# A change to a kernel

A Trainium2 kernel in raw Bass. Each change is traced through the code before it is run; then its result is given, and at the end why.

## The inputs

From the reference program:

~~~python
D_MODEL = 1024
BATCH = 1
SEQ = 256
DEPTH = 2
PLE_DIM = 256
DIFF_HEADS = 8
DIFF_HEAD_DIM = 64
DIFF_V_DIM = 2 * DIFF_HEAD_DIM
MLA_HEADS = 8
MLA_Q_RANK = 384
MLA_KV_RANK = 256
MLA_NOPE_DIM = 64
MLA_ROPE_DIM = 32
MLA_V_DIM = 64
ROPE_THETA = 10000.0
REL_BUCKETS = 32
REL_MAX_DIST = 128
DENSE_FF = 2816
N_EXPERTS = 8
TOP_K = 2
EXPERT_FF = 3584
EXPERT_BLOCK = 128
Q_BLOCK = 128
EPS = 1e-5
DEEPNORM_ALPHA = (2.0 * DEPTH) ** 0.25
DEEPNORM_BETA = (8.0 * DEPTH) ** -0.25
N_DENSE = (DEPTH + 1) // 2
N_MOE = DEPTH // 2
DIFF_Q_COLS = DIFF_HEADS * 2 * DIFF_HEAD_DIM
DIFF_K_COLS = DIFF_HEADS * 2 * DIFF_HEAD_DIM
DIFF_V_COLS = DIFF_HEADS * DIFF_V_DIM
GATE_COLS = 2 * D_MODEL
IN_SIZES = (DIFF_Q_COLS, DIFF_K_COLS, DIFF_V_COLS, MLA_Q_RANK, MLA_KV_RANK, MLA_ROPE_DIM, GATE_COLS)
IN_SPLIT_IDX = [sum(IN_SIZES[:j + 1]) for j in range(len(IN_SIZES) - 1)]
IN_COLS = sum(IN_SIZES)
GRID_W = 64
EPS_2 = 1e-6
A_HEADS = 8
A_KV_HEADS = 2
A_HEAD_DIM = 64
A_BLOCK = 128
def setup_inputs(seed=0):
    out = dict(first_inputs(seed))
    for name, value in second_inputs(seed + 1).items():
        if name != "x":
            out[name + "_2"] = value
    return out
def setup_inputs(seed=0):
    import zlib
    import numpy as np
    out = dict(_drawn_inputs(seed))
    spreads = {}
    factors = {'b_gate': 4.847,
     'diff_subln_g': 3.43,
     'mla_q_norm_g': 4.995,
     'mla_kv_norm_g': 7.088,
     'q_norm_g_2': 8.0,
     'k_norm_g_2': 8.0}
    for name, (base, spread) in spreads.items():
        noise = np.random.default_rng([zlib.crc32(name.encode()), seed]).standard_normal(out[name].shape)
        drawn = base * np.exp(spread * noise) if base else spread * noise
        out[name] = jnp.asarray(drawn.astype(out[name].dtype))
    for name, factor in factors.items():
        out[name] = (out[name] * factor).astype(out[name].dtype)
    return out
~~~

## The kernel

This version passes the check below. Parts that the changes do not touch are left out, as marked.

~~~python
import math
from contextlib import ExitStack
from dataclasses import dataclass
import concourse.bass as bass
from concourse import mybir
from concourse.alu_op_type import AluOpType as ALU
F32 = mybir.dt.float32
F32R = mybir.dt.float32r
I32 = mybir.dt.int32
I16 = mybir.dt.int16
ACT = mybir.ActivationFunctionType
AX = mybir.AxisListType
ALPHA = 4.0 ** 0.25
NEG = -1.0e30
NRAW = 5
NHL = 3
AHEAD = 2
NLOAD = 8
# ... lines 19 to 25 stand in the diff
        return self.same
    def same(self, *a, **k):
        return self
# ... lines 29 to 37 left out
    def up(self, name, *keys, by=1):
        if name not in self.sems:
            self.sems[name] = self.new(name)
        self.n[name] = self.n.get(name, 0) + by
        for key in keys:
            self.found[key] = (self.sems[name], self.n[name])
        return self.sems[name], by
    def at(self, *key):
        if self.known is None:
            return None, 0
        return self.known[key]
    def counted(self):
        self.known, self.found, self.n = self.found, {}, {}
class Memory:
    def __init__(self, nc, ctx):
        self.nc, self.serial = nc, 0
        t = lambda name, shape, dt=F32, c=ctx, side=None: self.new(name, shape, dt, c, side)
        hl = lambda name, shape, c, side=None: (self.new(name + "h", shape, F32R, c, side),
                                                self.new(name + "l", shape, F32R, c, side))
        self.ps = [ctx.enter_context(nc.psum_tensor(f"ps{i}", [128, 1024], F32)) for i in range(4)]
# ... lines 58 to 61 left out
        self.xT = hl("xT", [128, 8, 256], ctx, "right")
# ... lines 63 to 73 left out
    def first(self, t, hl, c):
# ... lines 75 to 77 left out
        with ExitStack() as c0:
# ... lines 79 to 81 left out
            with ExitStack() as c1:
# ... lines 83 to 103 left out
                self.obT = hl("obT", [128, 4, 256], c1)
                self.lq, self.sg = t("lq", [128, 4, 64], F32, c1), t("sg", [128, 128], F32, c1)
                self.w, self.wT = t("w", [128, 2, 384], F32, c1), t("wT", [128, 2, 384], F32, c1)
                t("apart", [128, 160], F32, c1)
                self.s = t("s", [128, 2, 2, 384], F32, c1)
                self.mx, self.sm = t("mx", [128, 2, 4], F32, c1), t("sm", [128, 2, 4], F32, c1)
            gap = t("gap", [128, 4, 2, 512], F32, c0, "right")
            self.m = t("m", [128, 2, 1024], F32, c0)
            self.oaT, self.mT = hl("oaT", [128, 8, 256], c0), hl("mT", [128, 8, 256], c0)
            self.lg, self.lb = t("lg", [128, 1024], F32, c0), t("lb", [128, 1024], F32, c0)
# ... lines 114 to 124 stand in the diff
            self.qr, self.kk = t("qr", [128, 2, 768], F32, c), t("kk", [128, 2, 8, 96], F32, c)
            with ExitStack() as c2:
                self.gq, self.gk = t("gq", [128, 384], F32, c2), t("gk", [128, 256], F32, c2)
                self.cqT, self.ckT = hl("cqT", [128, 3, 256], c2, "right"), hl("ckT", [128, 2, 256], c2, "right")
            self.qTm, self.kTm = t("qTm", [96, 8, 256], F32, cm, "right"), t("kTm", [96, 8, 256], F32, cm, "right")
# ... lines 130 to 138 stand in the diff
            with ExitStack() as c1:
                self.lgt, self.rv = t("lgt", [128, 2, 8], F32, c1), t("rv", [128, 8], F32, c1)
                self.ky, self.oh = t("ky", [128, 2, 8], F32, c1), t("oh", [128, 2, 2, 8], F32, c1)
                self.mm, self.kx = t("mm", [128, 2, 2], F32, c1), t("kx", [128, 2], F32, c1)
                self.g12, self.tri = t("g12", [128, 3, 2], F32, c1), t("tri", [128, 2, 128], F32, c1)
            with ExitStack() as c1:
                self.fg1, self.fb1 = t("fg", [128, 1024], F32, c1), t("fb", [128, 1024], F32, c1)
# ... lines 146 to 151 stand in the diff
            self.gm, self.odn = t("gm", [128, 4, 2, 512], F32, c0), t("odn", [128, 2, 8, 64], F32, c0)
            with ExitStack() as c1:
                self.bd = t("bd", [128, 2, 32], F32, c1)
                self.qkv = t("qkv", [128, 3, 2, 512], F32, c1)
                self.mk, self.ng = t("mk", [128, 16, 64], F32, c1), t("ng", [128, 64], F32, c1)
                with ExitStack() as c2:
                    self.grid(t, hl, c2)
                with ExitStack() as c2:
                    self.delta(t, c2)
            self.md, self.obT3 = t("md", [128, 2, 1024], F32, c0), hl("obT2", [128, 4, 256], c0)
# ... lines 162 to 188 left out
        self.S = [[t(f"S{d}{k}", [128, 4, 64], F32, c) for k in range(2)] for d in range(2)]
# ... lines 190 to 199 left out
        self.split = None
# ... lines 201 to 204 left out
class Plan:
    def __init__(self, a, m, lead=True):
        self.a, self.m, self.slot, self.gemms, self.order = a, m, {}, {}, []
# ... lines 208 to 214 left out
        held = set(JOINT.values())
        for step in self.order:
            late = step[0] in ("ln", "rms", "out") and step[1] in held
            if step[0] == "u":
                self.unit[step[1:]] = len(self.units)
# ... lines 220 to 226 stand in the diff
    def mixer(self, i):
        a, m = self.a, self.m
        W = a["w_in"][i]
        xt = [("xT", "x0", 4)] if i == 0 else [("xT", "f0", 1)]
        job = []
        for nm, n0 in (("q", 0), ("k", 1024)):
            for cb in range(2):
                job += self.gemm((nm, i, cb), "qkv", m.xT, W, "b", 8, n0 + 512 * cb, 512, xt)
        for cb in range(2):
            job += self.gemm(("v", i, cb), "qkv", m.xT, W, "a", 8, 2048 + 512 * cb, 512, xt)
        o = self.order
        far, bias = lambda *n: [("far", k) for k in n], lambda *n: [("bias", k) for k in n]
        cq = self.gemm(("cq", i), "mla", m.xT, W, "a", 8, 3072, 384, xt)
        ck = self.gemm(("ck", i), "mla", m.xT, W, "a", 8, 3456, 288, xt)
        uq = self.gemm(("uq", i, 0), "mla", m.cqT, a["w_uq"][i], "a", 3, 0, 512, [("cqT", i)])
        uq += self.gemm(("uq", i, 1), "mla", m.cqT, a["w_uq"][i], "a", 3, 512, 256, [("cqT", i)])
        ukv = self.gemm(("ukv", i, 0), "mla", m.ckT, a["w_ukv"][i], "a", 2, 0, 512, [("ckT", i)])
# ... lines 244 to 272 left out
        for cb in (2, 3, 0, 1):
            job += self.gemm(("g", i, cb), "gate", m.xT, W, "a", 8, 3744 + 512 * cb, 512, xt)
        for cb in range(2):
# ... lines 276 to 292 left out
        for cb in range(2):
            o += self.gemm(("bd", i, cb), "merge", m.oaT, a["w_branch_diff"][i], "a", 8, 512 * cb, 512,
                           [("oaT", i, 0), ("oaT", i, 4)])
        o += [("mT", i, 0), ("mT", i, 1)]
# ... lines 297 to 307 stand in the diff
            for cb in range(2):
# ... lines 309 to 327 stand in the diff
            o += [("gains",)] if ex == 7 else []
            o += [("begin", ex), ("turn", ex)]
            for cb in range(7):
                o += self.gemm(("e1", ex, cb), "moe", m.xT, W1, "m", 8, 512 * cb, 512, xg)
                if cb > 0:
                    o += [("across", ex, cb - 1)]
                o += self.gemm(("e3", ex, cb), "moe", m.xT, W3, "m", 8, 512 * cb, 512, xg)
                if cb == 5 and ex < 7:
                    o += [("select", ex + 1)]
            if ex < 7:
                o += [("gather", ex + 1)]
            o += [("across", ex, 6)]
            for cb in range(2):
                o += self.gemm(("e2", ex, cb), "moe", m.hTe, W2, "m", 28, 512 * cb, 512,
                               [("hTe", ex, c) for c in range(7)])
                if cb == 1:
                    o += [("scatter", ex, 0)]
            o += [("scatter", ex, 1), ("finish", ex)]
    def mixer2(self, l):
        a, m, o = self.a, self.m, self.order
        W = a["w_in_2"][l]
        o += [("rms", f"n{l}")]
        xt = [("xT", f"n{l}", 1)]
# ... lines 351 to 354 left out
        bd = self.gemm(("bd2", l), "conv", m.xT, W, "a", 8, 2304, 32, xt)
# ... lines 356 to 365 left out
        oat = [self.gemm(("oat", l, cb), "gate", m.oaT2, a["w_o_attn_2"][l], "a", 4, 512 * cb, 512, [("obT2", l)])
# ... lines 367 to 376 left out
        for cb in range(2):
            o += self.gemm(("od", l, cb), "merge2", m.obT3, a["w_o_dn_2"][l], "a", 4, 512 * cb, 512, [("odT", l)])
        o += [("mdT", l, 0), ("mdT", l, 1)]
        for cb in range(2):
# ... lines 381 to 405 left out
    def ffn2(self, l):
        a, m, o = self.a, self.m, self.order
        o += [("rms", f"f2{l}"), ("fstart", l)]
        xt = [("xT", f"f2{l}", 1)]
        for cb in range(6):
# ... lines 411 to 414 left out
        dn = [self.gemm(("dn", l, cb), "ffn2", m.hT2, a["w_down_2"][l], "a", 22, 512 * cb, 512, need) for cb in range(2)]
# ... lines 416 to 418 left out
class Engine:
    def __init__(self, k, e):
        self.e, self.p, self.m, self.a, self.c = e, k.plan, k.m, k.a, k.counts
        self.at = k.counts.at
        self.prev, self.next_unit, self.tiles = None, 0, 2
    def up(self, name, *keys):
        sem, by = self.c.up(name, *keys)
        self.prev = (sem, self.c.n[name])
        return sem, by
    def psum(self, *key):
        return self.m.ps[self.p.slot[key]]
# ... lines 430 to 445 left out
    def more(self):
        self.ahead(min(self.p.end[self.j] + 1 + AHEAD, len(self.p.units)))
# ... lines 448 to 470 left out
class Tensor(Engine):
# ... lines 472 to 489 left out
    def do(self, step):
        what, a = step[0], step[1:]
# ... lines 492 to 536 left out
        elif what == "mT":
            self.e.wait_ge(*self.at("m", *a))
            self.turned("merge", self.m.m, ("mT",) + a, 4 * a[1], 4)
# ... lines 540 to 545 stand in the diff
        elif what == "route":
            self.route()
        elif what == "gather":
            self.gather(*a)
# ... lines 550 to 569 left out
        elif what in ("dd", "de", "kq", "gram", "qkT", "t0", "lq", "lu", "du", "s1", "s2"):
# ... lines 571 to 585 left out
        ps, (xh, xl) = self.psum(*g), G.x
# ... lines 587 to 603 left out
    def unit(self, g, j):
# ... lines 605 to 614 left out
        ps = self.psum(*g)
        if len(G.needs) == len(G.units):
            self.e.wait_ge(*self.at(*G.needs[j]))
        elif j == 0 and G.split:
            self.e.wait_ge(*self.at("xT", G.split, 0))
# ... lines 620 to 632 left out
        else:
            for t in reversed(range(self.tiles)) if G.form == "m" else range(2):
                c = slice(t * 128, t * 128 + 128)
                if j == 0 and t == 1 and G.split:
                    self.normed(G.split, 1)
                    self.e.wait_ge(*self.at("xT", G.split, 1))
# ... lines 639 to 647 left out
        ps = self.fill(key, key)
# ... lines 649 to 654 left out
    def normed(self, tag, t):
        if tag[0] == "n" or tag[0:2] == "f2":
            self.e.wait_ge(*self.at("rms", tag, t))
            self.tile("ln", self.m.hrm, tag, t)
        elif tag != "f1":
            self.e.wait_ge(*self.at("ln", tag, t))
            self.tile("ln", self.m.x, tag, t)
    def tile(self, stage, src, tag, t):
        ps = self.fill(("xT", tag, t), ("xT", tag, t))
        for k in range(8):
            ins = self.e.transpose(ps[:, k * 128:k * 128 + 128], src[:, t, k * 128:k * 128 + 128], self.m.ident[:, :])
        ins.then_inc(*self.up("turned_" + stage, ("full", "xT", tag, t)))
    def heads(self, stage, src, key, h0, hc, dk):
        ps = self.fill(key, key)
# ... lines 669 to 675 left out
        ps = self.fill(key, ("bias", i))
# ... lines 677 to 689 left out
        e, m, ps = self.e, self.m, self.psum("far", i)
# ... lines 691 to 709 left out
        ps = self.fill(("ms", i, hp), ("ms", i, hp))
# ... lines 711 to 719 left out
        ps = self.fill(key, key)
# ... lines 721 to 727 left out
        ps = self.fill(("mp", i, hp), ("ob", i, hp))
# ... lines 729 to 741 left out
        ps = self.fill(("ds", i, h), ("ds", i, h))
# ... lines 743 to 750 left out
        ps = self.fill(("dv", i, h), ("oa", i, h))
# ... lines 752 to 758 left out
        ps = self.psum("dv", i, h)
# ... lines 760 to 768 left out
    def route(self):
        e, m = self.e, self.m
        ps = self.fill(("pos",), ("cnt",))
        e.wait_ge(*self.at("mask"))
        e.wait_ge(*self.at("ld", "tri"))
        e.matmul(ps[:, 0:8], m.tri[:, 0, :], m.mask[:, 0, :], start=True, stop=True)
        e.matmul(ps[:, 8:16], m.tri[:, 1, :], m.mask[:, 0, :], start=True, stop=False)
        e.matmul(ps[:, 8:16], m.tri[:, 0, :], m.mask[:, 1, :], start=False, stop=True)
        e.matmul(ps[0:1, 16:24], m.tri[:, 1, 0:1], m.mask[:, 0, :], start=True, stop=False)
        ins = e.matmul(ps[0:1, 16:24], m.tri[:, 1, 0:1], m.mask[:, 1, :], start=False, stop=True)
        ins.then_inc(*self.up("mm_route", ("full", "pos")))
        e.wait_ge(*self.at("cnt"))
        self.count = [e.value_load(m.cnt[0:1, ex:ex + 1], min_val=0, max_val=256) for ex in range(8)]
    def gather(self, ex):
# ... lines 783 to 796 left out
        ps = self.fill(("turn", ex), ("selgT", ex))
# ... lines 798 to 802 left out
    def across(self, ex, cb):
        e, m = self.e, self.m
        ps = self.fill(("ac", ex, cb), ("hTe", ex, cb))
        e.wait_ge(*self.at("ev", "e3", ex, cb))
# ... lines 807 to 811 left out
    def scatter(self, ex, cb):
        e, m = self.e, self.m
        ps = self.fill(("sc", ex, cb), ("y", ex, cb))
        e.wait_ge(*self.at("selgT", ex))
        e.wait_ge(*self.at("ev", "e2", ex, cb))
# ... lines 817 to 824 left out
        ps = self.fill(key, key)
# ... lines 826 to 833 left out
        ps = self.fill(("gTq", l), ("gTq", l))
# ... lines 835 to 840 left out
        ps = self.fill(("gTk", l), ("gTk", l))
# ... lines 842 to 850 left out
        ps = self.fill(("gs", l, hp), ("gs", l, hp))
# ... lines 852 to 859 left out
        ps = self.fill(("gp", l, hp), ("ob2", l, hp))
# ... lines 861 to 870 left out
        if what in ("dd", "de", "kq", "gram", "qkT"):
# ... lines 872 to 876 left out
    def delta_front(self, what, l, t=0, d=0):
# ... lines 878 to 933 left out
    def delta_inverse(self, what, *a):
# ... lines 935 to 937 left out
        W, Q, R = m.W[d], m.Q[d], m.R[d]
# ... lines 939 to 978 left out
        S = m.S[d][(2 * step + n) % 2]
        before = (l, step, d, 0) if n else (l, 0, d, 1)
# ... lines 981 to 992 left out
        ps = self.fill(("s2",) + K4, ("od",) + K4)
# ... lines 994 to 1004 left out
        ps = self.fill(key, free)
# ... lines 1006 to 1009 left out
def bands(ps, n=2):
    return ps[:, :].rearrange("p (t n) -> p t n", t=n)
def halves(x_):
    return x_.rearrange("p (r a n) -> p a r n", r=4, a=2)
class Scalar(Engine):
# ... lines 1015 to 1022 left out
    def high(self, stage, key, src, dst):
        self.e.wait_ge(*self.at("full", *key))
        self.e.activation(dst, src, ACT.Copy).then_inc(*self.up("hi_" + stage, ("hiT",) + key))
# ... lines 1026 to 1032 left out
    def do(self, step):
        e, m, what, a = self.e, self.m, step[0], step[1:]
# ... lines 1035 to 1099 left out
        elif what == "route":
# ... lines 1101 to 1104 left out
            e.activation(m.xs[0][:, :, :], m.x[:, :, :], ACT.Copy).then_inc(*self.up("a_route", ("xsh",)))
# ... lines 1106 to 1126 left out
        elif what == "ctr":
            e.wait_ge(*self.at("full", "ctr", *a))
            e.activation(m.qkv[:, a[1]], bands(self.psum("ctr", *a)), ACT.Copy).then_inc(*self.up("a_conv", ("ctr",) + a))
# ... lines 1130 to 1147 left out
        elif what in ("dd", "de", "kq", "qkT", "t0", "lq", "du"):
# ... lines 1149 to 1153 left out
        elif what == "mdT":
            self.high("merge2", ("mdT",) + a, bands(self.psum("mdT", *a), 4), m.mT2[0][:, 4 * a[1]:4 * a[1] + 4, :])
        elif what == "fend":
# ... lines 1157 to 1163 stand in the diff
                e.activation(m.hT[0][:, 4 * cb:4 * cb + n, :],
                             m.tmp[:, 0:2 * G.w].rearrange("p (k n) -> p k n", n=256), ACT.Copy) \
                    .then_inc(*self.up("hi_ffn", ("hiT", "hT", cb)))
            return
        ps = self.psum(*g)
# ... lines 1169 to 1171 left out
        if nm in ("q", "k"):
            dst = m.qT if nm == "q" else m.kT
            e.activation(dst[:, 4 * g[2]:4 * g[2] + 4, :], bands(ps, 4), ACT.Copy).then_inc(*self.up("a_qkv", ("ev",) + g))
# ... lines 1175 to 1177 left out
        elif nm in ("cq", "ck"):
            dst = m.cq if nm == "cq" else m.ck
            e.activation(dst[:, :, :], bands(ps)[:, :, 0:G.w], ACT.Copy).then_inc(*self.up("a_latent", ("ev",) + g))
        elif nm == "uq":
            e.activation(m.qr[:, :, G.n0:G.n0 + G.w], bands(ps)[:, :, 0:G.w], ACT.Copy) \
                .then_inc(*self.up("a_latent", ("ev",) + g))
        elif nm == "ukv":
            cb = g[2]
            for t in range(2):
                pv = ps[:, t * 512:t * 512 + 512].rearrange("p (h n) -> p h n", h=4)
                e.activation(m.kk[:, t, 4 * cb:4 * cb + 4, 0:64], pv[:, :, 0:64], ACT.Copy)
                ins = e.activation(m.vm[:, t, 4 * cb:4 * cb + 4, :], pv[:, :, 64:128], ACT.Copy)
            ins.then_inc(*self.up("a_latent", ("ev",) + g))
        elif nm == "w1":
# ... lines 1192 to 1197 stand in the diff
            gE = m.gE if g[1] == 0 else m.gE1
            e.activation(gE[:, :, :], bands(ps), ACT.Sigmoid).then_inc(*self.up("a_ple", ("ev",) + g))
        elif nm == "rt":
            e.activation(m.lgt[:, :, :], bands(ps)[:, :, 0:8], ACT.Copy).then_inc(*self.up("a_route", ("ev",) + g))
# ... lines 1202 to 1212 left out
        elif nm == "dc":
            if g[2] == 2:
                e.wait_ge(*self.at("tap", g[1], 0))
            e.activation(m.cin[g[2] % 2][:, :, 2:258], bands(ps, 4), ACT.Copy).then_inc(*self.up("a_conv", ("ev",) + g))
# ... lines 1217 to 1220 left out
        elif nm == "gm":
            e.activation(m.gm[:, (g[2] + 2) % 4], bands(ps), ACT.Sigmoid).then_inc(*self.up("a_gate2", ("ev",) + g))
# ... lines 1223 to 1225 left out
        elif nm == "ka":
            pv = ps[:, :].rearrange("p (t h n) -> p t h n", t=2, n=64)
            e.activation(m.qk[:, :, 8:10, :], pv[:, :, 0:2, :], ACT.Copy)
            e.activation(m.va[:, :, :, :], pv[:, :, 2:4, :], ACT.Copy).then_inc(*self.up("a_grid", ("ev",) + g))
# ... lines 1230 to 1248 left out
    def beta(self, g, ps):
        e, m, l = self.e, self.m, g[1]
        e.activation(m.bd[:, :, :], bands(ps)[:, :, 0:32], ACT.Copy).then_inc(*self.up("a_beta", ("ev",) + g))
# ... lines 1252 to 1259 left out
        e.activation(m.bd[:, :, 0:16], m.bd[:, :, 0:16], ACT.Sigmoid).then_inc(*self.up("a_beta", ("beta", l)))
# ... lines 1261 to 1285 left out
    def rms(self, tag):
        l = int(tag[-1])
        g = ("dn", l - 1) if tag[0] == "n" else ("wo2", l)
        if tag == "n0":
            for t in range(2):
                self.e.wait_ge(*self.at("ln", "f1", t))
# ... lines 1292 to 1310 left out
    def delta(self, what, *a):
# ... lines 1312 to 1324 left out
        elif what == "de":
            e.wait_ge(*self.at("e1", *a))
            e.activation(m.E[d], m.E[d], ACT.Exp, scale=-1.0).then_inc(*self.up("a_delta", ("e2",) + a))
# ... lines 1328 to 1342 left out
    def copy(self, full, key, dst, o, n, parts=0):
# ... lines 1344 to 1347 left out
class Vector(Engine):
# ... lines 1349 to 1359 left out
    def rsqrt(self, key, dst, src, scale, eps, post=1.0):
        e = self.e
        e.wait_ge(*self.prev)
        e.tensor_scalar(dst, src, scale, eps, ALU.mult, ALU.add).then_inc(*self.up("d_root", ("rs",) + key))
# ... lines 1364 to 1368 left out
    def do(self, step):
        e, m, what, a = self.e, self.m, step[0], step[1:]
# ... lines 1371 to 1397 left out
        elif what == "ms":
# ... lines 1399 to 1401 left out
            e.scalar_tensor_tensor(m.sm_[:, b], bands(self.psum("ms", *a))[:, :, 0:384], 96.0 ** -0.5, mb, ALU.mult,
                                   ALU.add).then_inc(*self.up("d_mla", ("ms",) + a))
# ... lines 1404 to 1420 left out
        elif what == "mT":
            self.low("merge", ("mT",) + a, bands(self.psum("mT", *a), 4), m.mT,
# ... lines 1423 to 1433 stand in the diff
            self.select(a[0])
        elif what == "gather":
            for d0 in (0, 4):
                key = ("xg", a[0], 1, d0)
                e.wait_ge(*self.at("full", *key))
                e.tensor_copy(m.xT[1][:, d0:d0 + 4, :], bands(self.psum(*key), 4)).then_inc(*self.up("d_moe", key))
        elif what == "across":
            ex, cb = a
            n = 128 * self.tiles
            self.low("moe", ("hTe", ex, cb), bands(self.psum("ac", ex, cb), 4)[:, :, 0:n], m.hTe,
                     (ALL, slice(4 * cb, 4 * cb + 4), slice(0, n)))
        elif what == "scatter":
# ... lines 1446 to 1448 left out
            e.tensor_tensor(yy, yy, bands(self.psum("sc", *a)), ALU.add).then_inc(*self.up("d_moe", ("y",) + a))
# ... lines 1450 to 1453 left out
                self.add_tile(("dn", 1, 1), t)
# ... lines 1455 to 1487 left out
        elif what in ("dd", "de", "gram", "t0", "lu", "du"):
            self.delta(what, *a)
        elif what in ("s1", "s2"):
# ... lines 1491 to 1505 left out
    def tables(self):
# ... lines 1507 to 1523 left out
        e.tensor_tensor(n, n, lo, ALU.add).then_inc(*self.up("d_table"))
# ... lines 1525 to 1532 left out
    def put_bias(self, i):
        e, m, ps = self.e, self.m, self.psum("far", i)
# ... lines 1535 to 1545 left out
        e.tensor_tensor(dst, src, mask, ALU.add).then_inc(*self.up("d_bias", ("bias", i)))
    def angles(self):
# ... lines 1548 to 1560 left out
        c1, c2 = 6.28125, 0.0019350051879882812
# ... lines 1562 to 1572 left out
        e.tensor_scalar(m.r1[:, :, :], m.r1[:, :, :], math.pi / 2, None, ALU.add).then_inc(*self.up("d_angle"))
# ... lines 1574 to 1577 left out
        e.tensor_tensor(m.r1[:, :, :], m.r1[:, :, :], m.kc[:, :, :], ALU.add).then_inc(*self.up("d_angle"))
        e.wait_ge(*self.prev)
        e.tensor_scalar(m.r1[:, :, :], m.r1[:, :, :], pi, -pi, ALU.min, ALU.max).then_inc(*self.up("d_angle", ("angle2",)))
    def latent_norm(self, i):
        e, m = self.e, self.m
        e.wait_ge(*self.at("ev", "ck", i))
        for nm, dst, n, g, gn, o in (("cq", m.cq, 384, m.gq, "gq", 0), ("ck", m.ck, 256, m.gk, "gk", 2)):
            sq, x_ = m.qr[:, :, 0:n], dst[:, :, 0:n]
            e.tensor_tensor(sq, x_, x_, ALU.mult).then_inc(*self.up("d_latent"))
# ... lines 1587 to 1595 left out
    def rope(self, i):
        e, m = self.e, self.m
        e.wait_ge(*self.at("ev", "ukv", i, 1))
# ... lines 1599 to 1601 left out
        for t in range(2):
            for src, nh in ((q4[:, t, :, 64:96], 8), (m.ck[:, t, 256:288].unsqueeze(1), 1)):
# ... lines 1604 to 1613 left out
                e.tensor_tensor(x2, r[2], r[3], ALU.add).then_inc(*self.up("d_rope"))
# ... lines 1615 to 1671 left out
    def diff_norm(self, i):
# ... lines 1673 to 1682 left out
        e.tensor_tensor(o16, o16, r.unsqueeze(2).broadcast_to([128, 16, 128]), ALU.mult).then_inc(*self.up("d_diff"))
        e.wait_ge(*self.prev)
        e.wait_ge(*self.at("ld", "sg", i))
        e.tensor_tensor(o16, o16, m.sg[:, :].unsqueeze(1).broadcast_to([128, 16, 128]), ALU.mult) \
            .then_inc(*self.up("d_diff", ("dnorm", i)))
    def layernorm(self, tag):
        e, m, x, i = self.e, self.m, self.m.x, int(tag[1])
        y = {"m": m.x, "f0": m.y0, "f1": m.y1}[tag if tag[0] == "f" else "m"]
        g, b, gn, bn = {"m": (m.lg, m.lb, "lg", "lb"), "f0": (m.fg, m.fb, "fg", "fb"),
                        "f1": (m.fg1, m.fb1, "fg", "fb")}[tag if tag[0] == "f" else "m"]
        e.wait_ge(*self.prev)
        for t in range(2):
# ... lines 1695 to 1702 stand in the diff
            e.bn_aggr(m.mv[:, t, :], m.stat[:, t, :]).then_inc(*self.up("d_ln"))
            e.wait_ge(*self.prev)
            e.tensor_scalar(r, m.mv[:, t, 1:2], 1.0, 1e-5, ALU.mult, ALU.add).then_inc(*self.up("d_root", ("rs", "ln", tag, t)))
# ... lines 1706 to 1708 left out
            elif tag != "f1":
                self.tile_low(tag, 0)
            e.scalar_tensor_tensor(y[:, t, :], y[:, t, :], m.mv[:, t, 0:1], g[:, :], ALU.subtract, ALU.mult) \
                .then_inc(*self.up("d_ln"))
            e.wait_ge(*self.at("sqrt", "ln", tag, t))
            e.reciprocal(r, r).then_inc(*self.up("d_ln"))
# ... lines 1715 to 1727 stand in the diff
            e.scalar_tensor_tensor(xx, xx, ALPHA, ps, ALU.mult, ALU.add).then_inc(*self.up("d_x", *keys))
        else:
            e.tensor_tensor(xx, xx, ps, ALU.add).then_inc(*self.up("d_x", *keys))
    def tile_low(self, tag, t):
        key = ("xT", tag, t)
        self.low("ln", key, bands(self.psum(*key), 8), self.m.xT, (ALL, ALL, slice(t * 128, t * 128 + 128)))
    def product(self, g, G):
# ... lines 1735 to 1741 stand in the diff
            _, l, cb, k = g
            if (cb, k) != (0, 0):
                self.convolve(l, cb - 1 + k, 1 - k)
# ... lines 1745 to 1748 left out
        cols = slice(512 * g[-1], 512 * g[-1] + 512) if nm != "z" else None
        if nm == "g":
# ... lines 1751 to 1753 left out
            e.tensor_tensor(m.g[:, g[2]], m.g[:, g[2]], bands(ps), ALU.add).then_inc(*self.up("d_gate", ("ev",) + g))
# ... lines 1755 to 1759 left out
        elif nm in ("bd", "od"):
            dst, gate = (m.m, m.g) if nm == "bd" else (m.md, m.gm)
            if nm == "bd":
                e.wait_ge(*self.at("gate", g[1], 0))
            e.wait_ge(*self.at("full", *g))
            e.tensor_tensor(dst[:, :, cols], bands(ps), gate[:, g[2]], ALU.mult).then_inc(*self.up("d_merge", ("ev",) + g))
# ... lines 1766 to 1775 stand in the diff
            e.tensor_tensor(m.x[:, :, cols], m.x[:, :, cols], bands(ps), ALU.add).then_inc(*self.up("d_x", ("ev",) + g))
        elif nm == "w1":
            n = 2 * G.w
            e.wait_ge(*self.at("sgm", g[1]))
            e.tensor_tensor(m.sgm[:, 0:n], ps[:, 0:n], m.sgm[:, 0:n], ALU.mult).then_inc(*self.up("d_ffn", ("ev",) + g))
        elif nm == "w3":
            cb, n = g[1], 2 * G.w
            e.wait_ge(*self.at("ev", "w1", cb))
            if cb:
                e.wait_ge(*self.at("hiT", "hT", cb - 1))
            e.wait_ge(*self.at("full", *g))
# ... lines 1787 to 1799 stand in the diff
            e.tensor_tensor(hh, bands(ps)[:, 0:self.tiles, :], hh, ALU.mult).then_inc(*self.up("d_moe", ("ev",) + g))
        elif nm == "e3":
            hh = m.hb[:, g[2] % 2, 0:self.tiles, :]
# ... lines 1803 to 1807 left out
            e.tensor_tensor(m.zs[:, :, :], bands(ps), m.zs[:, :, :], ALU.mult).then_inc(*self.up("d_conv", ("ev",) + g))
        elif nm == "oat":
            e.wait_ge(*self.at("ev", "gm", g[1], g[2]))
# ... lines 1811 to 1817 stand in the diff
        rb = m.rv[:, :].unsqueeze(1).broadcast_to([128, 2, 8])
        wide = lambda x_: x_.unsqueeze(2).broadcast_to([128, 2, 8])
        for s in range(2):
            e.tensor_reduce(m.mm[:, s, :], m.lgt[:, :, :], AX.X, ALU.max).then_inc(*self.up("d_route"))
            e.wait_ge(*self.prev)
            e.tensor_tensor(m.ky[:, :, :], m.lgt[:, :, :], wide(m.mm[:, s, :]), ALU.is_equal).then_inc(*self.up("d_route"))
# ... lines 1824 to 1828 left out
            e.tensor_tensor(m.oh[:, s, :, :], rb, wide(m.kx[:, :]), ALU.is_equal).then_inc(*self.up("d_route"))
            e.wait_ge(*self.prev)
            if s == 0:
                e.scalar_tensor_tensor(m.lgt[:, :, :], m.oh[:, 0, :, :], -3.0e38, m.lgt[:, :, :], ALU.mult, ALU.add) \
                    .then_inc(*self.up("d_route"))
                e.wait_ge(*self.prev)
        e.tensor_tensor(m.mask[:, :, :], m.oh[:, 0, :, :], m.oh[:, 1, :, :], ALU.add) \
# ... lines 1836 to 1841 stand in the diff
        e.reciprocal(m.g12[:, 1, :], m.g12[:, 1, :]).then_inc(*self.up("d_route"))
        e.wait_ge(*self.prev)
        e.tensor_tensor(m.g12[:, 2, :], m.g12[:, 0, :], m.g12[:, 1, :], ALU.mult).then_inc(*self.up("d_route"))
        e.wait_ge(*self.prev)
        for s in range(2):
            ins = e.tensor_tensor(m.oh[:, s, :, :], m.oh[:, s, :, :], wide(m.g12[:, 1 + s, :]), ALU.mult)
        ins.then_inc(*self.up("d_route"))
        e.wait_ge(*self.prev)
        e.tensor_tensor(m.gate[:, :, :], m.oh[:, 0, :, :], m.oh[:, 1, :, :], ALU.add)
        e.wait_ge(*self.at("full", "pos"))
        ps = self.psum("pos")
# ... lines 1853 to 1860 left out
    def select(self, ex):
        e, m = self.e, self.m
        if ex == 0:
            e.wait_ge(*self.prev)
            e.wait_ge(*self.at("ld", "iota"))
# ... lines 1866 to 1897 left out
    def head_norm(self, sem, key, x3, n, g, sq, o, scale, post, done, first=()):
# ... lines 1899 to 1905 left out
        e.tensor_tensor(x3, x3, r.unsqueeze(2).broadcast_to([128, n, 64]), ALU.mult).then_inc(*self.up(sem, done))
        if g is not None:
            e.wait_ge(*self.prev)
            e.tensor_tensor(x3, x3, g.unsqueeze(1).broadcast_to([128, n, 64]), ALU.mult).then_inc(*self.up(sem, done))
    def tap(self, l, j, k):
        e, m, cin = self.e, self.m, self.m.cin[j % 2]
        if k == 0:
# ... lines 1913 to 1917 left out
            e.wait_ge(*self.at("ev", "dc", l, j))
# ... lines 1919 to 1927 left out
    def grid_norm(self, l, t, gi):
# ... lines 1929 to 1931 left out
        e.wait_ge(*self.at("ev", "ka", l))
# ... lines 1933 to 1937 left out
    def grid_rope(self, l, t):
# ... lines 1939 to 1953 left out
        e.tensor_tensor(x2, r[3], r[2], ALU.add).then_inc(*self.up("d_grid"))
# ... lines 1955 to 1957 left out
    def beta(self, g):
# ... lines 1959 to 1964 left out
        e.tensor_tensor(dl, dl, dtb, ALU.add).then_inc(*self.up("d_beta"))
# ... lines 1966 to 1970 left out
        e.tensor_scalar(m.sp[:, :, :], m.sp[:, :, :], 1.0, None, ALU.add).then_inc(*self.up("d_beta", ("sp2", l)))
        e.wait_ge(*self.at("sp3", l))
        e.scalar_tensor_tensor(dl, dl, 0.0, m.sp[:, :, :], ALU.max, ALU.add).then_inc(*self.up("d_beta"))
        e.wait_ge(*self.prev)
        e.scalar_tensor_tensor(dl, dl, -1.0, alb, ALU.mult, ALU.mult).then_inc(*self.up("d_beta", ("dl", l)))
    def delta(self, what, *a):
        e, m, K = self.e, self.m, a[-3:]
        l, d = a[0], a[-1]
        wide = lambda x_, n=64: x_.unsqueeze(2).broadcast_to([128, 8, n])
# ... lines 1980 to 1982 left out
        if what == "dd":
# ... lines 1984 to 1995 left out
            e.tensor_tensor(m.dsm[:, 3], m.dsm[:, 1], m.bd[:, :, 0:16], ALU.mult).then_inc(*self.up("d_delta", ("sm3", l)))
# ... lines 1997 to 2005 left out
        elif what == "gram":
# ... lines 2007 to 2009 left out
            for d in range(2):
                e.wait_ge(*self.at("e2", *a, d))
# ... lines 2012 to 2033 left out
        else:
# ... lines 2035 to 2038 left out
            e.tensor_tensor(m.R[d][:, :, 64:128], kh, wide(sm(3, t, d)), ALU.mult).then_inc(*self.up("d_delta", ("R",) + K))
            e.wait_ge(*self.at("full", "lu", 5, *K))
            e.tensor_tensor(heads(m.Q[d][:, :]), qh, wide(sm(1, t, d)), ALU.mult).then_inc(*self.up("d_delta", ("qf",) + K))
            e.tensor_tensor(heads(m.kd[d][:, :]), kh, wide(sm(2, t, d)), ALU.mult).then_inc(*self.up("d_delta", ("kd",) + K))
    def delta_scan(self, what, l, step, d, n):
# ... lines 2044 to 2060 left out
        ps = self.psum("s2", *K4)
# ... lines 2062 to 2065 left out
        else:
            e.wait_ge(*self.at("sg", *K4))
            e.tensor_tensor(new[:, :, :], new[:, :, :], sv, ALU.add).then_inc(*self.up("d_delta", ("S",) + K4))
        oo = m.odn[r, t, :, :].rearrange("p h n -> p (h n)")
        e.wait_ge(*self.at("full", "o", *K4))
        if step == 0:
            e.tensor_copy(oo, ps[r, 512:1024]).then_inc(*self.up("d_delta", ("od",) + K4))
        else:
            e.tensor_tensor(oo, oo, ps[r, 512:1024], ALU.add).then_inc(*self.up("d_delta", ("od",) + K4))
        if not first:
            e.wait_ge(*self.prev)
            e.wait_ge(*self.at("full", "sq", *K4))
            e.tensor_tensor(halves(oo), halves(oo), part("sq"), ALU.add).then_inc(*self.up("d_delta", ("oq",) + K4))
# ... lines 2079 to 2114 left out
class Pool(Engine):
# ... lines 2116 to 2118 left out
    def load(self, key, dst, src):
        n = len(self.landed)
        if n >= NLOAD:
            self.e.wait_ge(*self.landed[n - NLOAD])
        name = f"load{n % NLOAD}"
        self.e.dma_start(dst, src).then_inc(*self.c.up(name, ("ld",) + key, by=16))
        self.landed.append((self.c.sems[name], self.c.n[name]))
    def rows(self, key, dst, src, n):
        self.load(key, dst, src.broadcast_to([128, n]))
# ... lines 2128 to 2140 left out
    def do(self, step):
        e, m, w, what, a = self.e, self.m, self.a, step[0], step[1:]
# ... lines 2143 to 2145 left out
        elif what == "dstart":
            i = a[0]
            e.wait_ge(*self.at("ob", i, 3))
            for k, nm in enumerate(("lambda_q1", "lambda_k1", "lambda_q2", "lambda_k2")):
                self.rows(("lq", i, k), m.lq[:, k, :], w[nm][i:i + 1, :], 64)
            self.rows(("sg", i), m.sg[:, :], w["diff_subln_g"][i:i + 1, :], 128)
            for cb in range(4):
                for t in range(2):
                    self.rows(("g", i, cb, t), m.g[:, cb, t, :], w["b_gate"][i:i + 1, 512 * cb:512 * cb + 512], 512)
        elif what == "oaT" and a[1] == 0:
            i = a[0]
            e.wait_ge(*self.at("dnorm", i))
# ... lines 2158 to 2181 stand in the diff
            self.rows(("fg", 1), m.fg1[:, :], w["ln_ffn_g"][1:2, :], 1024)
            self.rows(("fb", 1), m.fb1[:, :], w["ln_ffn_b"][1:2, :], 1024)
        elif what == "rms" and a[0] == "n0":
            e.wait_ge(*self.at("y", 7, 1))
            self.rows(("gn", "n0"), m.gn[:, :], w["norm_mix_g_2"][0:1, :], 1024)
        elif what == "mdT" and a[1] == 1:
            l = a[0]
            e.wait_ge(*self.at("md", *a))
            self.rows(("gn", f"f2{l}"), m.gn[:, :], w["norm_ffn_g_2"][l:l + 1, :], 1024)
# ... lines 2191 to 2193 left out
        elif what == "cstart":
            l = a[0]
            e.wait_ge(*self.at("xT", f"n{l}", 1))
# ... lines 2197 to 2209 left out
        elif what == "fstart":
            l = a[0]
            e.wait_ge(*self.at("xT", f"f2{l}", 1))
# ... lines 2213 to 2240 left out
class Sync(Engine):
# ... lines 2242 to 2244 left out
    def run(self):
# ... lines 2246 to 2253 left out
        e.wait_ge(*self.at("ev", "dn", 1, 0))
        for t in range(2):
            e.wait_ge(*self.at("ev", "dn", 1, 1, t))
# ... lines 2257 to 2269 left out
        for engine in (Tensor, Scalar, Vector, Pool, Sync):
# ... lines 2271 to 2295 left out
def constants():
# ... lines 2297 to 2309 left out
    for low in (True, False):
        for k in range(6):
            b = 1 << k
            blk = (i // (2 * b)) == (j // (2 * b))
            up, dn = (i, j) if low else (j, i)
            ms.append(blk & (up % (2 * b) >= b) & (dn % (2 * b) < b))
    dn = np.tile(np.stack(ms, 1).astype(f), (2, 1, 1))
    i, j = np.arange(128)[:, None], np.arange(128)[None, :]
    tri = np.stack([i < j, np.ones((128, 128), bool)], 1).astype(f)
# ... lines 2319 to 2347 left out
~~~

## The check

Each version is built for the chip and then run in the instruction-level simulator with its race detector on. The run must end, and the outputs must be finite and agree with the reference within bounds. A version can fail by a data race, a semaphore race, a deadlock, NaN or inf, wrong values, a read of memory that it has not written, or a refusal by the build. The simulator fills memory that was never written with NaN and refuses most reads of bytes that still belong to an earlier tile.

## Change 1, to the kernel above

~~~diff
--- before.py
+++ after.py
@@ -19,7 +19,7 @@
 ALL = slice(None)
 PARTS = ((0, 0, 256), (1, 256, 128))
 JOINT = {("wo", 0, 1): "m0", ("wo", 1, 1): "m1", ("wo2", 0, 1): "f20", ("wo2", 1, 1): "f21", ("dn", 0, 1): "n1",
-         ("dn", 1, 1): "out"}
+         ("dn", 1, 1): "out", ("w2", 1): "f0"}
 ORDER = [(a_, r_) for r_ in range(4) for a_ in range(2)]
 class Dry:
     def __getattr__(self, name):
@@ -114,11 +114,14 @@
         with ExitStack() as c0:
             self.y0 = t("y", [128, 2, 1024], F32, c0)
             with ExitStack() as c1:
+                self.pf, self.pTe, self.gE, self.gP = self.ple(t, hl, c1)
+            with ExitStack() as c1:
                 self.hT = hl("hT", [128, 22, 256], c1)
                 self.tmp, self.sgm = t("tmp", [128, 1024], F32, c1), t("sgm", [128, 1024], F32, c1)
-            self.pf, self.pTe = t("pf", [128, 2, 256], F32, c0), hl("pTe", [128, 2, 256], c0)
-            self.gE = t("gE", [128, 2, 512], F32, c0)
-            self.fg, self.fb = t("fg", [128, 1024], F32, c0), t("fb", [128, 1024], F32, c0)
+                self.fg, self.fb = t("fg", [128, 1024], F32, c1), t("fb", [128, 1024], F32, c1)
+    def ple(self, t, hl, c):
+        g = t("gE", [128, 2, 512], F32, c)
+        return (t("pf", [128, 2, 256], F32, c), hl("pTe", [128, 2, 256], c), g, t("gP", [128, 2, 2, 512], F32, c))
     def latent(self, t, hl, cm):
         with ExitStack() as c:
             self.cq, self.ck = t("cq", [128, 2, 384], F32, c), t("ck", [128, 2, 288], F32, c)
@@ -130,9 +133,6 @@
             self.ra = t("ra", [128, 4, 8, 16], F32, c)
     def moe(self, t, hl, c):
         self.y1 = t("y", [128, 2, 1024], F32, c)
-        with ExitStack() as c0:
-            self.pf1, self.pTe1 = t("pf", [128, 2, 256], F32, c0), hl("pTe", [128, 2, 256], c0)
-            self.gE1 = t("gE", [128, 2, 512], F32, c0)
         with ExitStack() as c0:
             self.gate, self.mask = t("gate", [128, 2, 8], F32, c0), t("mask", [128, 2, 8], F32, c0)
             self.pos, self.cnt = t("pos", [128, 2, 8], F32, c0), t("cnt", [1, 8], I32, c0)
@@ -146,6 +146,8 @@
             self.xs, self.iota = hl("xs", [128, 2, 1024], c0), t("iota", [128, 256], I16, c0)
             self.sel, self.selg = t("sel", [128, 2, 256], F32R, c0), t("selg", [128, 2, 256], F32, c0)
             self.selgT = t("selgT", [128, 2, 256], F32, c0)
+            with ExitStack() as c1:
+                self.pf1, self.pTe1, self.gE1, self.gP1 = self.ple(t, hl, c1)
             self.hTe, self.hb = hl("hTe", [128, 28, 256], c0), t("hb", [128, 2, 2, 512], F32, c0)
     def second(self, t, hl, c):
         with ExitStack() as c0:
@@ -220,7 +222,7 @@
                 self.units.append(self.gemms[step[1]].units[step[2]])
                 late = step[1] in JOINT and step[2] == len(self.gemms[step[1]].units) - 1
             self.end.append(len(self.units) + (step[0] == "soon") - late)
-        self.split = {g.split for g in self.gemms.values()}
+        self.split = {g.split for g in self.gemms.values()} | {"m0", "m1"}
     def gemm(self, key, *args):
         self.gemms[key] = Gemm(*args)
         return [("u", key, j) for j in range(len(self.gemms[key].units))]
@@ -297,11 +299,19 @@
         for cb in range(2):
             o += self.gemm(("wo", i, cb), "merge", m.mT, a["w_out"][i], "a", 8, 512 * cb, 512,
                            [("mT", i, 0), ("mT", i, 1)])
+            o += [("pT", i)] if cb == 0 else []
         o += [("ln", f"m{i}")]
     def ffn(self, i):
         a, m, o = self.a, self.m, self.order
         xt = [("xT", f"m{i}", 1)]
+        pg, pp = [], []
+        for cb in range(2):
+            pg.append(self.gemm(("pg", i, cb), "ple", m.xT, a["w_ple_gate"][i], "a", 8, 512 * cb, 512, xt))
+            pp += self.gemm(("pp", i, cb), "ple", m.pTe if i == 0 else m.pTe1, a["w_ple_proj"][i], "a", 2, 512 * cb, 512,
+                            [("pT", i)])
+        o += pp[0:1] + [("second", f"m{i}")] + pp[1:2]
         if i == 0:
+            o += pg[0] + pg[1]
             for cb in range(6):
                 for nm, W in (("w1", a["dense_w1"][0]), ("w3", a["dense_w3"][0])):
                     o += self.gemm((nm, cb), "ffn", m.xT, W, "b", 8, 512 * cb, min(512, 2816 - 512 * cb), xt)
@@ -309,19 +319,12 @@
                 o += self.gemm(("w2", cb), "ffn", m.hT, a["dense_w2"][0], "a", 22, 512 * cb, 512,
                                [("hT", c) for c in range(6)])
         else:
-            o += [("yx",)]
-        o += [("pT", i)]
-        for cb in range(2):
-            o += self.gemm(("pg", i, cb), "ple", m.xT, a["w_ple_gate"][i], "a", 8, 512 * cb, 512, xt)
-            o += self.gemm(("pp", i, cb), "ple", m.pTe if i == 0 else m.pTe1, a["w_ple_proj"][i], "a", 2, 512 * cb, 512,
-                           [("pT", i)])
-        if i == 1:
-            self.moe(xt)
+            o += self.gemm(("rt",), "route", m.xT, a["router_w"][0], "a", 8, 0, 8, xt)
+            o += [("rank",)] + pg[0] + [("route",)] + pg[1][0:1] + [("select", 0)] + pg[1][1:2] + [("gather", 0)]
+            self.moe()
         o += [("ln", f"f{i}")]
-    def moe(self, xt):
+    def moe(self):
         a, m, o = self.a, self.m, self.order
-        o += self.gemm(("rt",), "route", m.xT, a["router_w"][0], "a", 8, 0, 8, xt)
-        o += [("route",), ("select", 0), ("gather", 0)]
         for ex in range(8):
             W1, W3, W2 = a["expert_w1"][0, ex], a["expert_w3"][0, ex], a["expert_w2"][0, ex]
             xg = [("xg", ex, half, d0) for half in range(2) for d0 in (0, 4)]
@@ -540,6 +543,8 @@
         elif what == "ln" or what == "rms":
             for t in range(1 if a[0] in self.p.split else 2):
                 self.normed(a[0], t)
+        elif what == "second":
+            self.normed(a[0], 1)
         elif what == "pT":
             self.e.wait_ge(*self.at("ld", "pf", a[0]))
             self.turned("ple", self.m.pf if a[0] == 0 else self.m.pf1, ("pT",) + a, 0, 2)
@@ -1157,7 +1162,7 @@
             self.convolved(a[0], 5, 1)
     def product(self, g, G):
         e, m, nm = self.e, self.m, g[0]
-        if nm in ("bo", "bd", "wo", "w2", "w3", "pp", "e3", "oat", "od", "wo2", "dn"):
+        if nm in ("bo", "bd", "wo", "w2", "w3", "e3", "oat", "od", "wo2", "dn"):
             if nm == "w3":
                 cb, n = g[1], G.w // 128
                 e.wait_ge(*self.at("ev", "w3", cb))
@@ -1192,6 +1197,9 @@
             if g[1]:
                 e.wait_ge(*self.at("ev", "w3", g[1] - 1))
             e.activation(m.sgm[:, 0:2 * G.w], ps[:, 0:2 * G.w], ACT.Sigmoid).then_inc(*self.up("a_ffn", ("sgm", g[1])))
+        elif nm == "pp":
+            gP = m.gP if g[1] == 0 else m.gP1
+            e.activation(gP[:, g[2]], bands(ps), ACT.Copy).then_inc(*self.up("a_ple", ("ev",) + g))
         elif nm == "pg":
             if g[2]:
                 e.wait_ge(*self.at("py", g[1], 0))
@@ -1423,11 +1431,11 @@
                      (ALL, slice(4 * a[1], 4 * a[1] + 4), ALL))
         elif what == "ln":
             self.layernorm(a[0])
-        elif what == "yx":
-            e.tensor_scalar(m.y1[:, :, :], m.x[:, :, :], ALPHA, None, ALU.mult).then_inc(*self.up("d_ple"))
         elif what == "pT":
             self.low("ple", ("pT",) + a, bands(self.psum("pT", *a), 4)[:, 0:2, :], m.pTe if a[0] == 0 else m.pTe1,
                      (ALL, ALL, ALL))
+        elif what == "rank":
+            self.rank()
         elif what == "route":
             self.route()
         elif what == "select":
@@ -1695,8 +1703,8 @@
             e.bn_stats(m.stat[:, t, 0:6], y[:, t, 0:512])
         for t in range(2):
             r = m.rs[:, t:t + 1]
-            if tag[0] == "m":
-                self.add_tile(("wo", i, 1), t)
+            if tag != "f1":
+                self.add_tile(("wo", i, 1) if tag[0] == "m" else ("w2", 1), t)
                 e.wait_ge(*self.prev)
             e.bn_stats(m.stat[:, t, 6:12], y[:, t, 512:1024]).then_inc(*self.up("d_ln"))
             e.wait_ge(*self.prev)
@@ -1715,13 +1723,15 @@
             e.wait_ge(*self.prev)
             e.scalar_tensor_tensor(x[:, t, :], y[:, t, :], r, b[:, :], ALU.mult, ALU.add) \
                 .then_inc(*self.up("d_ln", ("ln", tag, t)))
+        if tag[0] == "m":
+            self.more()
         if tag != "f1":
             self.tile_low(tag, 1)
-        if tag in JOINT.values():
+        if tag == "f0":
             self.more()
     def add_tile(self, g, t):
         e, m = self.e, self.m
-        xx, ps = m.x[:, t, 512:1024], bands(self.psum(*g))[:, t, :]
+        xx, ps = (m.y0 if g[0] == "w2" else m.x)[:, t, 512:1024], bands(self.psum(*g))[:, t, :]
         e.wait_ge(*self.at("full", *g, t))
         keys = [("ev",) + g + (t,)] + ([("ev",) + g] if t else [])
         if g[0] == "wo":
@@ -1735,7 +1745,7 @@
         e, m, nm = self.e, self.m, g[0]
         if g in JOINT:
             return
-        if nm in ("q", "k", "v", "cq", "ck", "uq", "ukv", "pg", "rt", "e2", "dc", "gm", "qa", "ka"):
+        if nm in ("q", "k", "v", "cq", "ck", "uq", "ukv", "pp", "rt", "e2", "dc", "gm", "qa", "ka"):
             return
         ps = self.psum(*g)
         if nm == "up":
@@ -1766,10 +1776,12 @@
             e.wait_ge(*self.prev)
             e.tensor_tensor(dst[:, :, cols], dst[:, :, cols], gate[:, 2 + g[2]], ALU.add) \
                 .then_inc(*self.up("d_merge", ("m" if nm == "bd" else "md",) + g[1:]))
-        elif nm in ("wo", "w2"):
-            dst = m.x if nm == "wo" else m.y0
+        elif nm == "w2":
             e.wait_ge(*self.at("full", *g))
-            e.scalar_tensor_tensor(dst[:, :, cols], m.x[:, :, cols], ALPHA, bands(ps), ALU.mult, ALU.add) \
+            e.tensor_tensor(m.y0[:, :, cols], m.y0[:, :, cols], bands(ps), ALU.add).then_inc(*self.up("d_x", ("ev",) + g))
+        elif nm == "wo":
+            e.wait_ge(*self.at("full", *g))
+            e.scalar_tensor_tensor(m.x[:, :, cols], m.x[:, :, cols], ALPHA, bands(ps), ALU.mult, ALU.add) \
                 .then_inc(*self.up("d_x", ("ev",) + g))
         elif nm in ("wo2", "dn"):
             e.wait_ge(*self.at("full", *g))
@@ -1787,13 +1799,14 @@
             e.tensor_tensor(m.tmp[:, 0:n], ps[:, 0:n], m.sgm[:, 0:n], ALU.mult).then_inc(*self.up("d_ffn", ("ev",) + g))
             self.low("ffn", ("hT", cb), m.tmp[:, 0:n].rearrange("p (k n) -> p k n", n=256), m.hT,
                      (ALL, slice(4 * cb, 4 * cb + G.w // 128), ALL))
-        elif nm == "pp":
-            gE, y = (m.gE, m.y0) if g[1] == 0 else (m.gE1, m.y1)
-            e.wait_ge(*self.at("ev", "pg", *g[1:]))
-            e.wait_ge(*self.at("full", *g))
-            e.tensor_tensor(gE[:, :, :], bands(ps), gE[:, :, :], ALU.mult).then_inc(*self.up("d_ple", ("ev",) + g))
+        elif nm == "pg":
+            gE, gP, y = (m.gE, m.gP, m.y0) if g[1] == 0 else (m.gE1, m.gP1, m.y1)
+            e.wait_ge(*self.at("ev", "pp", *g[1:]))
+            e.wait_ge(*self.at("ev", *g))
+            e.tensor_tensor(gE[:, :, :], gP[:, g[2]], gE[:, :, :], ALU.mult).then_inc(*self.up("d_ple"))
             e.wait_ge(*self.prev)
-            e.tensor_tensor(y[:, :, cols], y[:, :, cols], gE[:, :, :], ALU.add).then_inc(*self.up("d_ple", ("py",) + g[1:]))
+            e.scalar_tensor_tensor(y[:, :, cols], m.x[:, :, cols], ALPHA, gE[:, :, :], ALU.mult, ALU.add) \
+                .then_inc(*self.up("d_ple", ("py",) + g[1:]))
         elif nm == "e1":
             hh = m.hb[:, g[2] % 2, 0:self.tiles, :]
             e.wait_ge(*self.at("hbs", *g[1:]))
@@ -1811,7 +1824,7 @@
             e.wait_ge(*self.at("full", *g))
             e.tensor_tensor(m.gm[:, 2 + g[2]], bands(ps), m.gm[:, 2 + g[2]], ALU.mult) \
                 .then_inc(*self.up("d_gate", ("ev",) + g))
-    def route(self):
+    def rank(self):
         e, m = self.e, self.m
         e.wait_ge(*self.at("ev", "rt"))
         e.wait_ge(*self.at("ld", "rv"))
@@ -1836,6 +1849,9 @@
             .then_inc(*self.up("d_route", ("mask",)))
         e.tensor_tensor(m.g12[:, 0, :], m.mm[:, 1, :], m.mm[:, 0, :], ALU.subtract) \
             .then_inc(*self.up("d_route", ("g12",)))
+    def route(self):
+        e, m = self.e, self.m
+        wide = lambda x_: x_.unsqueeze(2).broadcast_to([128, 2, 8])
         e.wait_ge(*self.at("gexp"))
         e.tensor_scalar(m.g12[:, 1, :], m.g12[:, 0, :], 1.0, None, ALU.add).then_inc(*self.up("d_route"))
         e.wait_ge(*self.prev)
@@ -2158,24 +2174,20 @@
             e.wait_ge(*self.at("ev", "bo", i, 1))
             self.rows(("lg", i), m.lg[:, :], w["ln_mix_g"][i:i + 1, :], 1024)
             self.rows(("lb", i), m.lb[:, :], w["ln_mix_b"][i:i + 1, :], 1024)
-        elif what == "pT":
+        elif what == "mT" and a[1] == 1:
             i = a[0]
-            if i == 0:
-                e.wait_ge(*self.at("ev", "w2", 1))
-            else:
-                e.wait_ge(*self.at("ln", "m1", 1))
+            e.wait_ge(*self.at("full", "mT", i, 1))
             self.load(("pf", i), (m.pf if i == 0 else m.pf1)[:, :, :], w["p"][i].rearrange("a (t p) d -> p (a t) d", p=128))
             if i == 0:
                 self.rows(("fg", 0), m.fg[:, :], w["ln_ffn_g"][0:1, :], 1024)
                 self.rows(("fb", 0), m.fb[:, :], w["ln_ffn_b"][0:1, :], 1024)
+            else:
+                self.rows(("rv",), m.rv[:, :], w["c_rev"], 8)
+                self.load(("tri",), m.tri[:, :, :], w["c_tri"])
+                self.rows(("iota",), m.iota[:, :], w["c_iota"], 256)
         elif what == "ln" and a[0] == "f0":
             e.wait_ge(*self.at("ln", "f0", 1))
             self.latent_rows(1)
-        elif what == "route":
-            e.wait_ge(*self.at("py", 1, 1))
-            self.rows(("rv",), m.rv[:, :], w["c_rev"], 8)
-            self.load(("tri",), m.tri[:, :, :], w["c_tri"])
-            self.rows(("iota",), m.iota[:, :], w["c_iota"], 256)
         elif what == "gains":
             for half in range(2):
                 e.wait_ge(*self.at("xg", 7, half, 4))
~~~

### Trace

1. Hunks in order.
- `JOINT` gains `("w2", 1): "f0"`: the last w2 block is added tile by tile inside layernorm f0.
- Layer 0 memory: `ple` (gE, pf, pTe, new gP) shares addresses with hT. fg and fb move behind sgm.
- Layer 1 memory: `ple` sits where hTe will be, behind xs, iota, sel, selg and selgT.
- `split` adds m0 and m1. `("pT", i)` moves between wo 0 and wo 1.
- `ffn` order: pp0, second, pp1, then pg. In layer 1: rt, rank, pg0, route, pg1 first unit, select 0, pg1 second unit, gather 0.
- Tensor gets `second`. Scalar evicts pp into gP. Vector loses yx and gains rank.
- Layernorm: `add_tile` also for f0, on y0; `more()` moves for the m tags.
- Vector product: w2 adds to y0; pg forms gP*gE and then y.
- Vector `route` is split into `rank` and `route`.
- Pool loads pf, fg, fb, rv, tri and iota at mT half 1.

2. Are the slices `pp[0:1]`, `pp[1:2]`, `pg[1][0:1]` and `pg[1][1:2]` complete? e2 has K = 28 chunks and seven needs; w2 has 22 and six needs. That fits four chunks per unit. pp with 2 chunks is one unit per cb, so two entries in all. pg with 8 chunks is two units. On that reading no unit is dropped.

3. Who transposes tile 1 of m? With m0 in `split`, `for t in range(1 if a[0] in self.p.split else 2)` does tile 0 only. `second` then calls `self.normed(a[0], 1)`, which waits for `("ln", tag, 1)`. Every pg, w1 and rt unit follows it, and they need `("xT", f"m{i}", 1)`. The assignment of `G.split` is left out. The printed lines show no second transposition.

4. Can PE, Scalar and Vector block each other around pp0? Let n be the index of unit pp0. The ln step is late, so its end is n-1. `more` is end+1+AHEAD = n+2, so the ordinary look-ahead appears to be n+1, which already converts unit n. Three high/low buffers mean that unit n replaces n-3, a wo unit that has run. Vector in layernorm waits for Scalar's high copy of xT m 0, which waits for full xT m 0, and that needs ln m 0. PE then runs pp0 and reaches `second` once ln m 1 is done. Vector's `more()` before `tile_low(tag, 1)` converts pp1 over n-2, the first unit of wo 1, also past. The Scalar side and the body of `ahead` are left out. If PSUM slots rotate, the fills are wo0, pT, wo1, xT0, pp0: pp0 takes wo0's slot, freed by the Vector product; xT1 takes pT's; pp1 takes wo1's after `add_tile`. No cycle appears.

5. Is pg right numerically? Scalar writes gP[:, cb] with ACT.Copy and gE with Sigmoid. Vector waits for `ev pp` and `ev pg`, multiplies, waits `self.prev`, then writes y[cols] = ALPHA*x + gE. For cb=0 cols is 0:512, for cb=1 it is 512:1024, so y is wholly initialised before w2 or scatter adds to it. Scalar's rewrite of gE for cb=1 still waits for `py` of cb 0. Both outputs and all inputs lie in SBUF, so the operands are legal. The removed yx is replaced by the ALPHA term.

6. Does w2 keep its scale exactly once? w2 0 does `y0 + ps`. w2 1 returns early through JOINT, and `add_tile(("w2", 1), t)` selects y0 and takes the branch without ALPHA. At t=1 it also publishes `("ev", "w2", 1)`, so the slot is freed. The wait between it and `bn_stats` is `self.prev`. In f0 the first-half statistics follow a wait on the last increment of Vector; w2 0 lies behind it. The key `full w2 1 t` comes from left-out PE code, which dn 1 (also form "a", 22 chunks) uses through the same table.

7. Lifetimes in layer 0. gE is 4096 B, pf 2048, pTe 4096, gP 8192: 18432 B, inside the first 22528 B of hT high. Who overwrites it first? Scalar's hT high for cb 0, behind Vector's w3 product, whose matmuls follow pp and pg on PE. Vector has finished reading gE and gP before w3 in its own strict FIFO. PE's pp reads of pTe precede w3 in PE order. hT low starts at 22528, past ple. fg and fb, live until f0, now stand behind sgm and are not under hT.

8. Early loads against the mixer. Pool waits for `full mT i 1`: PE has read all of m, and the bd products that read oaT, and the gates, are finished. mT, lg and lb are still live. In layer 0, if y0 begins where m does, gE and pf lie in oaT high, pTe at 14336..18432 in oaT too, and gP at 18432..26624 reaches 2048 B into mT high. gP is written only after full pp, behind all wo matmuls. fg at 61440 is then past lb, which ends at 49152. Lines 79 to 81, which could shift m, are left out.

9. The same for layer 1. y1 8192, small gates, xs 16384, iota 512 and three times 2048 put gE near 31.3 KiB from the moe base, pf1 about 4 KiB higher, and pTe1 after it. With one common base pf1 would meet mT. However, `first` opens its own tensors in lines 75 to 77 and 79 to 81 before m, and the order of the outer stacks is left out. The offset cannot be formed. This stays the main open risk, for pf1, rv, tri and iota alike.

10. Router order. Vector: rank (mask, g12), pg0, route waits for `gexp`. Scalar: rt copy, pg0 sigmoid, then route with exp. PE: route after pg0, waits for mask and tri; it stalls for cnt, which Vector's route supplies without needing pg1. Scalar's pg1 waits for py of cb 0, produced before Vector's route. No cycle. `wide` is defined again in route; `rb` is used in the printed rank lines only.

11. Does gather destroy xT under pg1? gather 0 comes after `pg[1][1:2]`; its writes to xT wait for full xg, behind the last pg matmul in PE's program order. select 0 between the two units touches only selection buffers in the printed lines. hTe first overwrites ple in across 0 0, which waits for ev e3 0 0, later on Vector than the pg1 product. rv, tri and lgt lie under xs high; the waits before that Scalar copy are in lines 1101 to 1104, left out.

12. Weighing. The arithmetic, step orders, PSUM frees and late overwrites all close. The riskiest new access is the pf1 load at mT half 1, closed only as far as `e.wait_ge(*self.at("full", "mT", i, 1))` reaches, with its placement against mT and lg/lb unseen. If that placement is bad, a data race is met first. The printed lines show no fault, so a pass is forecast with that reservation.

Verdict before the run: it passes the check (chance of passing: 69 in 100).

### Result

The version passed the check. It also gave the right result on a Trainium2 chip.

## Why change 1 passed

A near version failed with a data race:

~~~text
RaceCondition: Single-core race (core 0)
WRITE(pf_86) without proper synchronization with prior op READ(m_77) which is PE instruction #1360, but this WRITE is only synchronized with PE instructions through #1359. The current op is SDMA packets on SWDGE queue 0 (qPoolDynamic) engines 0,1,2,3,4,5,6,7,8,9,10,11,12,13,14,15 (#26 on engine 0).
Prior Instruction I-13089 :  PE Matmult wait:S[lo_merge]>=1 out=[dt.float32@ps0_set:[[1024, 128], [1, 128]]] in=[dt.float32@ident_15_set:[[128, 128], [1, 128]], dt.float32@m_77_set:[[2048, 128], [1, 128]]] start_tensor_calc=True stop_tensor_calc=True is_transpose=True tile_size=(128, 128) tile_position=(0, 0) 
[cut]
~~~

From that version to this one:

~~~diff
--- before.py
+++ after.py
@@ -2177,5 +2177,5 @@
         elif what == "mT" and a[1] == 1:
             i = a[0]
-            e.wait_ge(*self.at("m", i, 1))
+            e.wait_ge(*self.at("full", "mT", i, 1))
             self.load(("pf", i), (m.pf if i == 0 else m.pf1)[:, :, :], w["p"][i].rearrange("a (t p) d -> p (a t) d", p=128))
             if i == 0:
~~~

The fragile place is Pool's early load of `pf` while `m` is still being transposed. The near version waited for `("m", i, 1)`. Vector increments that when it has written the merged half; it says nothing of PE's later transposes that read `m`. The message names exactly this pair: WRITE `pf_86`, an SDMA write on the SWDGE queue, against READ `m_77` by PE instruction #1360, with the write ordered only through #1359. Counting the printed allocations on from `m_77` (`oaT` and `mT` two each, `lg`, `lb`, `y`, `gE`) makes `pf_86` likely the layer 0 tensor, so there `pf` shares bytes with `m`.

This version waits for `self.at("full", "mT", i, 1)`, the completion of the last transpose group. The body of `turned` is left out; the printed `tile` puts its increment on the last transpose. The Trainium skill's TensorE page states that matmuls start and complete in program order, so that count covers both halves' reads. The deciding rule, that a writer reusing bytes must be ordered after their last reader and not only after their producer, fits the message. The simulator passed, and the chip gave the right result.

The trace in hindsight. The forecast was right. Step 8 decided it: after `full mT i 1`, "PE has read all of m". Its layout premise, "if y0 begins where m does, gE and pf lie in oaT high", does not hold: the message puts `pf_86` on `m_77`. Step 9's "near 31.3 KiB" is false: 8192 + 224 + 16384 + 512 + 6144 = 31456 bytes, 30.7 KiB. Step 12 looked at pf1 against mT and lg/lb, while the pair shown is likely layer 0's `pf` against `m`, though the wait is the same line. Steps 3, 4, 6, 8, 9 and 11 rested partly on left-out lines, and step 4 also on a guessed look-ahead and slot rotation. The pass settles the doubts about placement, loads and deadlock for this version.

To carry over. When a load is moved earlier into memory that shares bytes with a live tensor, list every reader of that tensor and check that the load's wait covers the completion of each of them, not only the completion of the tensor's producer.
